# A change to a kernel

A Trainium2 kernel in Tile. Each change is traced through the code before it is run; then its result is given, and at the end why.

## The inputs

From the reference program:

~~~python
D_MODEL = 1024
BATCH = 1
SEQ = 512
DEPTH = 1
D_MIX = D_MODEL
D_REC = D_MIX // 2
D_ATT = D_MIX - D_REC
N_LRU_BLOCKS = 8
LRU_BLOCK = D_REC // N_LRU_BLOCKS
LRU_C = 8.0
CONV_WIDTH = 4
HEAD_DIM = 64
N_HEADS = D_ATT // HEAD_DIM
DILATED_PATTERNS = ((128, 1), (512, 4), (2048, 16))
ROPE_THETA = 10000.0
NORM_EPS = 1e-6
NEG_INF = -1e30
D_IN_PROJ = 2 * D_REC + 4 * D_ATT
SPLIT_IDX = (D_REC, 2 * D_REC, 2 * D_REC + D_ATT, 2 * D_REC + 2 * D_ATT, 2 * D_REC + 3 * D_ATT)
GRID_W = 64
CTX_LEN = 256
N_BRANCH = 3
BRANCH_WIDTH = D_MODEL // 2
POOL_WINDOWS = (2, 4, 8, 16)
POOL_GROUPS = len(POOL_WINDOWS)
POOL_GROUP_DIM = BRANCH_WIDTH // POOL_GROUPS
DIFF_HEAD_DIM = 64
DIFF_HEADS = BRANCH_WIDTH // (2 * DIFF_HEAD_DIM)
DIFF_V_DIM = 2 * DIFF_HEAD_DIM
DIFF_QK_WIDTH = DIFF_HEADS * 2 * DIFF_HEAD_DIM
DIFF_V_WIDTH = DIFF_HEADS * DIFF_V_DIM
ROPE_AXIS_FREQS = DIFF_HEAD_DIM // 4
Q_BLOCK = 128
RWKV_HEAD = 64
RWKV_HEADS = BRANCH_WIDTH // RWKV_HEAD
DECAY_LORA = 64
def setup_inputs(seed=0):
    out = dict(first_inputs(seed))
    for name, value in second_inputs(seed + 1).items():
        if name != "x":
            out[name + "_2"] = value
    return out
def setup_inputs(seed=0):
    import zlib
    import numpy as np
    out = dict(_drawn_inputs(seed))
    spreads = {}
    factors = {'conv_b': 3.531,
     'b_rg_a': 8.0,
     'b_rg_x': 8.0,
     'norm1_g_2': 4.24,
     'norm2_g_2': 3.234,
     'pool_scale_2': 3.405,
     'q_norm_g_2': 8.0,
     'k_norm_g_2': 8.0,
     'lambda_qk_2': 4.548,
     'subln_g_2': 27.596,
     'decay_w2_2': 6.55,
     'aaa_a0_2': 2.711,
     'aaa_a2_2': 3.628,
     'k_k_2': 22.417,
     'k_a_2': 3.399,
     'gn_w_2': 43.028,
     'gn_b_2': 64.0}
    for name, (base, spread) in spreads.items():
        noise = np.random.default_rng([zlib.crc32(name.encode()), seed]).standard_normal(out[name].shape)
        drawn = base * np.exp(spread * noise) if base else spread * noise
        out[name] = jnp.asarray(drawn.astype(out[name].dtype))
    for name, factor in factors.items():
        out[name] = (out[name] * factor).astype(out[name].dtype)
    return out
~~~

## The kernel

This version passes the check below. Parts that the changes do not touch are left out, as marked.

~~~python
import math
from contextlib import ExitStack
import numpy as np
import concourse.bass as bass
import concourse.tile as tile
from concourse import mybir
F32 = mybir.dt.float32
F32R = mybir.dt.float32r
I32 = mybir.dt.int32
AF = mybir.ActivationFunctionType
ALU = mybir.AluOpType
AX = mybir.AxisListType
PSUM = bass.MemoryType.PSUM
# ... lines 14 to 18 left out
_VEC = [
    ("c", 8), ("c_2", 8), ("c_ctx_2", 8), ("norm_pre", 8), ("conv_w", 16), ("conv_b", 4),
    ("b_rg_a", 4), ("b_rg_x", 4), ("lru_lambda", 4), ("norm_rec", 4), ("norm_att", 4),
    ("norm1_g_2", 8), ("norm2_g_2", 8), ("pool_scale_2", 4), ("subln_g_2", 1),
    ("shift_mu_2", 30), ("decay_w0_2", 8), ("aaa_a0_2", 8), ("k_k_2", 4), ("k_a_2", 4),
    ("r_k_2", 4), ("gn_w_2", 4), ("gn_b_2", 4), ("b_ada", 24), ("b_ada_2", 48),
# ... lines 25 to 31 left out
def _consts():
# ... lines 33 to 37 left out
    def add(name, a):
# ... lines 39 to 42 left out
        groups[g].append(a)
# ... lines 44 to 103 left out
def _pack(inputs):
    f = {k: np.asarray(v) for k, v in inputs.items()}
    cols = []
    for name, w in _VEC:
        v = f[name].reshape(-1, 128)
        assert v.shape[0] == w, (name, v.shape)
        cols.append(v.T)
# ... lines 111 to 118 left out
    A = {}
# ... lines 120 to 130 left out
    A["ctx"] = f["ctx_2"][0]
    A["w_ada_2"] = f["w_ada_2"][0]
    A["bada_2r"] = f["b_ada_2"]
# ... lines 134 to 144 left out
        A[n] = f[n + "_2"][0]
    return {k: np.ascontiguousarray(v) for k, v in A.items()}
class K:
    pass
def build(tc, A, out, dbg=None, upto=99):
    with ExitStack() as ctx:
        _build(ctx, tc, A, out, dbg, upto)
def _build(ctx, tc, A, out, dbg, upto):
    nc = tc.nc
    V, SC, GP, PE, SY = nc.vector, nc.scalar, nc.gpsimd, nc.tensor, nc.sync
    cp = ctx.enter_context(tc.tile_pool(name="cp", bufs=1))
    wctx = ctx.enter_context(ExitStack())
    hp = wctx.enter_context(tc.tile_pool(name="hp", bufs=1, side="right"))
    kp = ctx.enter_context(tc.tile_pool(name="kp", bufs=1))
    dp = ctx.enter_context(tc.tile_pool(name="dp", bufs=1, space=DRAM))
    cur = {}
    def weights(name, bufs, side):
        if cur.get("wctx"):
            cur["wctx"].close()
            cur["wctx"] = None
        if bufs:
            cur["wctx"] = ctx.enter_context(ExitStack())
            cur["wp"] = cur["wctx"].enter_context(tc.tile_pool(name=name, bufs=1, side=side))
            cur["wb"] = bufs
    weights("wp", 4, "right")
    def subpool(name, nb):
        if cur.get("sub"):
            cur["sub"].close()
            cur["sub"] = None
        if nb is None:
            return
        cur["sub"] = ctx.enter_context(ExitStack())
        cur["bp"] = cur["sub"].enter_context(tc.tile_pool(name=name, bufs=1))
        NB.clear()
        NB.update(nb)
    def scope(name, nb):
        subpool(None, None)
        if cur.get("ctx"):
            cur["ctx"].close()
            cur["ctx"] = None
        if nb is None:
            return
        cur["ctx"] = ctx.enter_context(ExitStack())
        cur["bp"] = cur["ctx"].enter_context(tc.tile_pool(name=name, bufs=1))
        NB.clear()
        NB.update(nb)
    NB = {}
    scope("b1", {"t2": 28, "t4": 8, "t1": 5})
    PB = {}
    def psum(name, bufs):
        if "pctx" in cur:
            cur["pctx"].close()
        cur["pctx"] = ctx.enter_context(ExitStack())
        cur["pp"] = cur["pctx"].enter_context(tc.tile_pool(name=name, bufs=1, space=PSUM))
        PB.clear()
        PB.update(bufs)
    psum("pp", {"mm": (3, 512), "aux": (3, 512), "big": (1, 1024)})
    def t2(name, dt=F32, w=512, tag="t2"):
        return cur["bp"].tile([128, w], dt, tag=tag, name=name, bufs=NB[tag])
    def ht(name, w=512):
        return hp.tile([128, w], F32R, tag="h", name=name, bufs=16)
    def sm(name, w=16, dt=F32):
        return cp.tile([128, w], dt, tag="s%d" % w, name=name, bufs=9)
    def ps(name, tag="mm"):
        return cur["pp"].tile([128, PB[tag][1]], F32, tag=tag, name=name, bufs=PB[tag][0])
    def dump(name, ap, r0=0, c0=0):
        if dbg is not None and name in dbg:
# ... lines 212 to 223 left out
    def vv(name):
        o, w = _VOFF[name]
        return vec[:, o:o + w]
    ident = cc("ident")
    nhalf = cc("nhalf")
    def load_chunk(w, c0, kt=8, name="w", nw=128, k0=0):
        raw = cur["wp"].tile([128, kt, nw], F32, tag="raw", name=name + "r", bufs=cur["wb"])
        SY.dma_start(raw, w.rearrange("(k p) n -> p k n", p=128)[:, k0:k0 + kt, c0:c0 + nw])
        return raw
    def split_chunk(raw, name="w"):
        kt, nw = raw.shape[1], raw.shape[2]
        hi = cur["wp"].tile([128, kt, nw], F32R, tag="hi", name=name + "h", bufs=cur["wb"])
        lo = cur["wp"].tile([128, kt, nw], F32R, tag="lo", name=name + "l", bufs=cur["wb"])
        SC.activation(hi, raw, AF.Copy)
        GP.tensor_tensor(lo, raw, hi.bitcast(F32), ALU.subtract)
# ... lines 239 to 243 left out
    def silu_cols(dst, src, tmp):
        SC.activation(tmp, src, AF.Tanh, scale=0.5)
        V.scalar_tensor_tensor(dst, tmp, 1.0, src, op0=ALU.add, op1=ALU.mult)
        V.tensor_scalar(dst, dst, 0.5, None, op0=ALU.mult)
    def rsq(ss, n, k, name):
        r = sm(name)
        V.tensor_scalar(r[:, :n], ss, 1.0 / k, EPS, op0=ALU.mult, op1=ALU.add)
        GP.tensor_tensor(r[:, :n], r[:, :n], nhalf[:, :n], ALU.pow)
        return r
    def mod_steps(w, st, v0, name, then):
        rr = []
        for c in range(4):
            r = t2(name, w=256, tag="t1")
            p = ps(name + "p", "mm")
            for kh in range(2):
                raw = load_chunk(w, v0 * 1024 + c * 256, kt=4, name=name + "w%d" % c, nw=256, k0=4 * kh)
                for g in range(4):
                    PE.matmul(p[32 * g:32 * g + 32, 0:256], st[:, 4 * kh + g, :], raw[:, g, :],
                              start=(kh == 0), stop=(kh == 1), tile_position=(0, 32 * g))
            SC.activation(r, p[:, 0:256], AF.Copy)
            rr.append(r)
            if c == 3:
                then(rr)
            yield
    def mod_rows(w, st, v0, name):
        res = []
        for _ in mod_steps(w, st, v0, name, res.extend):
            pass
        return res
    fill = []
    def step(n=1):
        while n and fill:
            try:
                next(fill[0])
                n -= 1
            except StopIteration:
                fill.pop(0)
    def row_cols(rr, name, bias, n=1):
        p = ps(name + "p", "mm")
        for k in range(8):
            PE.matmul(p[:, k * n:(k + 1) * n], rr[k // 2][:, 128 * (k % 2):128 * (k % 2 + 1)], cc("sel8")[:, :n],
                      start=True, stop=True)
        o = sm(name)
        for j in range(n):
            V.tensor_tensor(o[:, 8 * j:8 * j + 8], p[:, :8 * n].rearrange("p (k r) -> p r k", r=n)[:, j, :], bias,
                            ALU.add)
        return o
    def row_dram(rr, name, bias, mul=None, scale=None):
        o = dp.tile([1, 1024], F32, name=name)
        for h in range(4):
            hs_ = slice(256 * h, 256 * (h + 1))
            b, m = t2(name + "b", w=256, tag="t1"), t2(name + "m", w=256, tag="t1")
            SY.dma_start(b[0:1], bias[:, hs_])
            p = ps(name + "p", "mm")
            PE.matmul(p[0:1, :256], cc("sel8")[:, 0:1], rr[h], start=True, stop=True)
            V.tensor_tensor(m[0:1], p[0:1, :256], b[0:1], ALU.add)
            if mul is not None:
                SY.dma_start(b[0:1], mul[:, hs_])
                V.tensor_tensor(m[0:1], m[0:1], b[0:1], ALU.mult)
            if scale is not None:
                V.tensor_scalar(m[0:1], m[0:1], scale, None, op0=ALU.mult)
            SY.dma_start(o[:, hs_], m[0:1])
        return o
    def stationary(name, srcs):
        st = cp.tile([128, 8, 32], F32, tag="st", name=name, bufs=2)
# ... lines 309 to 322 left out
    def mod_T(xs, gs, sh, name, out):
        n = len(xs) * 128
        hs = []
        for f in range(8):
            p = ps(name + "T%d" % f, "aux")
# ... lines 328 to 333 left out
            (V if f % 2 else GP).tensor_tensor(l, h32[:, :n], h.bitcast(F32), ALU.subtract)
            hs.append((h, l))
        return hs
    def hl(src, name, w=512):
# ... lines 338 to 345 left out
    for i in range(4):
        t = t2("x%d" % i, w=1024, tag="t4")
        SY.dma_start(t, A["x"][128 * i:128 * (i + 1), :])
        xt.append(t)
    st1 = stationary("st1", [vv("c")])
    norm_rows(xt, "h1")
    r_sc = mod_rows(A["w_ada"], st1, 1, "m1sc")
    c_sc = row_cols(r_sc, "c_sc", vv("b_ada")[:, 8:16])
    r_sh = mod_rows(A["w_ada"], st1, 0, "m1sh")
    c_sh = row_cols(r_sh, "c_sh", vv("b_ada")[:, 0:8])
    gs1 = sm("gs1")
    V.scalar_tensor_tensor(gs1[:, :8], c_sc[:, :8], 1.0, vv("norm_pre"), op0=ALU.add, op1=ALU.mult)
    bp = cur["bp"]
# ... lines 359 to 372 left out
    for q, (dst, ph) in enumerate(((COS, 0.25), (SIN, 0.0))):
        kk = t2("kk%d" % q)[:, :128].rearrange("p (i r) -> p i r", i=4)
        V.tensor_scalar(kk, ang, 1.0 / TWO_PI, ph, op0=ALU.mult, op1=ALU.add)
        V.tensor_scalar(kk, kk, MAGIC, None, op0=ALU.add)
        V.tensor_scalar(kk, kk, MAGIC, None, op0=ALU.subtract)
        r = t2("rr%d" % q)[:, :128].rearrange("p (i r) -> p i r", i=4)
# ... lines 379 to 413 left out
    def rope(src, cos, sin, name):
        a = t2(name + "a")
        o = t2(name + "o")
        GP.tensor_tensor(o.rearrange("p (h r) -> p h r", r=64), src.rearrange("p (h r) -> p h r", r=64),
# ... lines 418 to 423 left out
    def to_feat(toks, name, n=4):
        res = []
        for f in range(4):
            p = ps(name + "T", "aux")
# ... lines 428 to 431 left out
            res.append(o)
# ... lines 433 to 439 left out
    st2 = stationary("st2", [vv("c_2"), vv("c_ctx_2")])
    gs2 = kp.tile([128, 8], F32, name="gs2")
    gsc = kp.tile([128, 8], F32, name="gsc")
    sh2 = kp.tile([128, 16], F32, name="sh2")
    W2D = {}
    def then_gate(rr):
        W2D["gp"] = row_dram(rr, "gpD", A["badar"][:, 2048:3072], mul=A["npost"])
    def then_sc2(rr):
        m = row_cols(rr, "m2scc", vv("b_ada_2")[:, 8:16], 2)
        V.scalar_tensor_tensor(gs2, m[:, :8], 1.0, vv("norm1_g_2"), op0=ALU.add, op1=ALU.mult)
        V.scalar_tensor_tensor(gsc, m[:, 8:16], 1.0, vv("norm1_g_2"), op0=ALU.add, op1=ALU.mult)
    def then_sh2(rr):
        V.tensor_copy(sh2, row_cols(rr, "m2shc", vv("b_ada_2")[:, 0:8], 2))
    fill.append(mod_steps(A["w_ada_2"], st2, 1, "m2sc", then_sc2))
    fill.append(mod_steps(A["w_ada_2"], st2, 0, "m2sh", then_sh2))
    fill.append(mod_steps(A["w_ada"], st1, 2, "m1gt", then_gate))
# ... lines 456 to 458 left out
    for ft in range(4):
        po = ps("po", "big")[:, :512]
        for e in range(2):
            rows = slice(64 * e, 64 * e + 64)
            pts = []
            for i in range(4):
                n = 128 * (i + 1)
                p = ps("ps", "aux")
# ... lines 467 to 471 left out
                P = t2("aP")
                SC.activation(P[:, :n], T[:, :n], AF.Exp, bias=st[:, 0:1], accum_out=st[:, 1:2])
                V.reciprocal(st[:, 2:3], st[:, 1:2])
                V.tensor_scalar(P[:, :n], P[:, :n], st[:, 2:3], None, op0=ALU.mult)
                pts.append(P)
            for j in range(4):
                pt = ps("pT", "aux")
# ... lines 479 to 487 left out
        SC.activation(y, po, AF.Copy, scale=0.5)
        yb.append(y)
        step(3)
    W2 = A["w_in_2"]
    qkg = kp.tile([128, 128], F32, name="qkg")
# ... lines 493 to 517 left out
    mu = vv("shift_mu_2")
    cmu = kp.tile([128, 15], F32, name="cmu")
    V.tensor_tensor(cmu, mu[:, 0:15], mu[:, 15:30], ALU.add)
    V.tensor_scalar(cmu, cmu, -1.0, 1.0, op0=ALU.mult, op1=ALU.add)
    def shift(dstt, p, n, col):
        SC.activation(dstt, p, AF.Copy, scale=cmu[:, col:col + 1])
# ... lines 524 to 532 left out
    lb = kp.tile([128, 16], F32, name="lb")
    V.tensor_scalar(lb[:, 0:8], vv("decay_w0_2"), 0.5, None, op0=ALU.mult)
    V.tensor_scalar(lb[:, 8:16], vv("aaa_a0_2"), 0.5, None, op0=ALU.mult)
    ka2 = kp.tile([128, 8], F32, name="ka2")
    V.tensor_scalar(ka2[:, 0:4], vv("k_a_2"), 0.5, None, op0=ALU.mult)
    V.tensor_scalar(ka2[:, 4:8], vv("k_a_2"), -0.5, 1.0, op0=ALU.mult, op1=ALU.add)
    def rw_prep(hs, n, ch0, lat, ptag):
# ... lines 540 to 547 left out
        def lora(w_, x_, d, f, b0, name):
# ... lines 549 to 551 left out
            th = t2(name)
            SC.activation(th[:, :n], pz[:, :n], AF.Tanh, scale=0.5, bias=lb[:, b0 + 4 * d + f:b0 + 4 * d + f + 1])
            return th
        wa = []
        def dst(b, p):
# ... lines 557 to 560 left out
            wa.append(t)
        for b in range(2):
            proj_feat(W2, R0 + 1536 + 128 * b, hs, n // 128, lambda _, p: dst(b, p), nw=128)
            yield
        for d in range(2):
            for f in range(4):
                th = lora(dw2, wa[0], d, f, 0, "thw")
                spill(kbD[d][:, chs, 2, f, :], th[:, :n])
            yield
        for hf in range(2):
            def dst(b, p):
# ... lines 572 to 575 left out
                SC.activation(rn, k, AF.Square, scale=vv("k_k_2")[:, f:f + 1])
# ... lines 577 to 581 left out
                V.scalar_tensor_tensor(rn, k, vv("k_k_2")[:, f:f + 1], rn, op0=ALU.mult, op1=ALU.mult)
                kk = rn
                spill(kkD[:, chs, f, :], kk)
                for d in range(2):
# ... lines 586 to 589 left out
                    GP.tensor_tensor(tha, tha, k, ALU.mult)
# ... lines 591 to 594 left out
            for b in range(2):
                proj_feat(W2, R0 + 512 + 256 * hf + 128 * b, hs, n // 128, lambda _, p: dst(b, p), nw=128)
                yield
        for hf in range(2):
# ... lines 599 to 612 left out
            for b in range(2):
                proj_feat(W2, R0 + 1024 + 256 * hf + 128 * b, hs, n // 128, lambda _, p: dst(b, p), nw=128)
                yield
        if not lat:
            return
        for hf in range(2):
# ... lines 619 to 623 left out
            for b in range(2):
                proj_feat(W2, R0 + 256 * hf + 128 * b, hs, n // 128, lambda _, p: dst(b, p), nw=128)
                yield
    def rw_gate(hs):
        gw2 = t2("gw2")
        SY.dma_start(gw2, A["gw2"])
        def dst(b, p):
            gl = t2("gl")
            shift(gl, p, S, 14)
            SC.activation(gl, gl, AF.Tanh, scale=0.5)
            V.tensor_scalar(gl, gl, 1.0, None, op0=ALU.add)
            for f in range(4):
                pg = ps("pgt", "mm")
                PE.matmul(pg, gw2[:, 128 * f:128 * (f + 1)], gl, start=True, stop=True)
                g_ = t2("g_")
                SC.activation(g_, pg, AF.Copy, scale=0.5)
                SY.dma_start(gD[:, f, :], g_)
        proj_feat(W2, 2048 + 1792, hs, 4, dst, nw=128)
    def ctx_steps():
        xc = []
        for i in range(2):
            t = t2("xc%d" % i, w=1024, tag="t4")
            SY.dma_start(t, A["ctx"][128 * i:128 * (i + 1), :])
            xc.append(t)
# ... lines 648 to 651 left out
        yield
        kc = tok_tiles(W2, 1024, "kc", hc, 2)
        yield
# ... lines 655 to 659 left out
        for f, o in enumerate(to_feat(kc, "kcT", 2)):
            h, l = hl(o[:, :C], "kcs", C)
# ... lines 662 to 665 left out
        yield
        yield from rw_prep(hc, C, 0, False, "aux")
    NC = (5, 0, 99)
    cx = ctx_steps()
    def cstep(n=1):
        for _ in range(n):
            next(cx, None)
    step(99)
    cstep(1)
    def feat_tiles(w, c0, name, hs, n, post):
        res = [None] * 4
        for hf in range(2):
            def dst(b, p):
                res[2 * hf + b] = post(2 * hf + b, p)
            proj_feat(w, c0 + 256 * hf, hs, n, dst)
        return res
    def conv(t, p):
        cw, cb = vv("conv_w"), vv("conv_b")
# ... lines 684 to 693 left out
    lam = vv("lru_lambda")
# ... lines 695 to 711 left out
    V.tensor_scalar(hb_[:, 0:4], vv("b_rg_a"), 0.5, None, op0=ALU.mult)
    V.tensor_scalar(hb_[:, 4:8], vv("b_rg_x"), 0.5, None, op0=ALU.mult)
# ... lines 714 to 717 left out
    for t in range(4):
        pr = ps("pr", "aux")
        PE.matmul(pr, wrg[:, t, :], xa[t], start=True, stop=True)
        r_ = t2("lr")
        SC.activation(r_, pr, AF.Tanh, bias=hb_[:, t:t + 1], scale=0.5)
        pi = ps("pi", "aux")
        PE.matmul(pi, wrg[:, 4 + t, :], xa[t], start=True, stop=True)
        i_ = t2("li")
        SC.activation(i_, pi, AF.Tanh, bias=hb_[:, 4 + t:5 + t], scale=0.5)
# ... lines 727 to 732 left out
        V.scalar_tensor_tensor(i_, i_, 1.0, xa[t], op0=ALU.add, op1=ALU.mult)
        la.append(a_)
        li.append(i_)
    SC.activation(lm, lm, AF.Sqrt, scale=-0.25)
    def silu_post(name):
        def post(t, p):
            th = t2(name + "th")
            SC.activation(th, p, AF.Tanh, scale=0.5)
            o = t2(name + "%d" % t)
            V.scalar_tensor_tensor(o, th, 1.0, p, op0=ALU.add, op1=ALU.mult)
            return o
        return post
    ga = feat_tiles(A["w_in"], 512, "ga", h1, 4, silu_post("ga"))
    ya = []
    for t in range(4):
        V.tensor_tensor(li[t], li[t], lm[:, t], ALU.mult)
        y = t2("ya%d" % t)
        V.tensor_tensor_scan(y, la[t], li[t], 0.0, op0=ALU.mult, op1=ALU.add)
        V.scalar_tensor_tensor(y, y, 0.5, ga[t], op0=ALU.mult, op1=ALU.mult)
        ya.append(y)
        dump("ya", y, 128 * t)
    def gate_b(t, p):
        th = t2("gbth")
        SC.activation(th, p, AF.Tanh, scale=0.5)
        V.scalar_tensor_tensor(th, th, 1.0, p, op0=ALU.add, op1=ALU.mult)
        GP.tensor_tensor(yb[t], yb[t], th, ALU.mult)
        dump("yb", yb[t], 128 * t)
    feat_tiles(A["w_in"], 2560, "gb", h1, 4, gate_b)
    def tok_ss(ys, name):
        p = ps(name + "p", "aux")
# ... lines 763 to 772 left out
    for f in range(8):
        src, g = (ya[f], vv("norm_rec")[:, f:f + 1]) if f < 4 else (yb[f - 4], vv("norm_att")[:, f - 4:f - 3])
        V.tensor_scalar(src, src, g, None, op0=ALU.mult)
        yhl.append(hl(src, "y%d" % f))
    cstep(NC[0])
    mix = [t2("mix%d" % i, w=1024, tag="t4") for i in range(4)]
    for cch in range(4):
        hh = halves(A["w_out"], 256 * cch)
        for i in range(4):
# ... lines 782 to 788 left out
            SC.activation(m, pa[:, :256], AF.Copy, scale=ra[:, i:i + 1])
# ... lines 790 to 792 left out
    SY.dma_start(GPB, W2D["gp"].to_broadcast([128, 1024]))
# ... lines 794 to 799 left out
    for i in range(4):
# ... lines 801 to 803 left out
        GP.tensor_tensor(mix[i], x0, mix[i], ALU.add)
# ... lines 805 to 810 left out
    weights("wp1", 3, "right")
    psum("pp2", {"mm": (2, 512), "aux": (4, 512), "big": (1, 1024)})
    scope("b2a", {})
    rp = cur["bp"]
# ... lines 815 to 826 left out
    def w1(name, shape=(4, 64), bufs=1, dt=F32):
        return rp.tile([128] + list(shape), dt, tag=name, name=name, bufs=bufs)
    def bc(ap, sh):
        return ap.to_broadcast(sh)
    XV, TT, SI = [], [], {}
    for i in range(2):
        XV.append(rp.tile([128, 2, 4, 128], F32, name="XV%d" % i))
        TT.append(rp.tile([128, 2, 4, 64], F32, name="TT%d" % i))
        GP.memset(XV[i], 0.0)
        GP.memset(TT[i], 0.0)
    for d in range(2):
        for e in range(2):
            t = rp.tile([128, 4, 64], F32, name="SI%d%d" % (d, e))
            GP.memset(t, 0.0)
# ... lines 841 to 843 left out
    def ph_a(d, c, s, AMB):
# ... lines 845 to 853 left out
        GP.memset(cs[:, :, 0:1] if d == 0 else cs[:, :, 64:65], 0.0)
# ... lines 855 to 860 left out
        SC.activation(ep, cs, AF.Exp, scale=-CW)
        em = w1("em")
        SC.activation(em, cs[:, :, o0:o0 + 64], AF.Exp, scale=CW)
        dec = w1("dec", (4, 1), 7)
        GP.tensor_copy(dec, ep[:, :, 64:65] if d == 0 else ep[:, :, 0:1])
        AR = w1("AR", (4, 2, 64), 6)
        GP.tensor_tensor(AR[:, :, 0, :], kr[:, 0], ep[:, :, d:d + 64], ALU.mult)
# ... lines 868 to 881 left out
        pb = ps("ptb", "big")
        for f in range(4):
            for e, rows in par:
                PE.transpose(pb[:, 512 * e + 64 * f:512 * e + 64 * f + 64],
                             BK[rows, f].rearrange("p a t -> p (a t)"), ident[rows, rows])
        for e in range(2):
            SC.activation(AMB[:, e, s, :, 128:192], pb[:, 512 * e:512 * e + 256].rearrange("p (f t) -> p f t", f=4),
                          AF.Copy, scale=sgn[:, e:e + 1])
# ... lines 890 to 911 left out
    def ph_b(d, chs, sts, AMB, bi):
# ... lines 913 to 929 left out
        pa, pz = ps("pta", "aux"), ps("pz0", "aux")
# ... lines 931 to 945 left out
        pi = ps("pi", "aux")
# ... lines 947 to 965 left out
        for s in range(2):
            px = ps("px", "aux")
# ... lines 968 to 994 left out
        for c in chs:
            s = c - c0
            W, dec = WW[s], sts[s][1]
            pc_ = ps("pch", "aux")
            for f in range(4):
                PE.matmul(pc_[E0, 256 + 64 * f:320 + 64 * f], W[:, 0, f, 64:128], S_e[:, f, :], start=True, stop=True,
                          tile_position=(0, 0))
                PE.matmul(pc_[E1, 256 + 64 * f:320 + 64 * f], W[:, 1, f, 64:128], S_o[:, f, :], start=True, stop=True,
                          tile_position=(0, 64))
            if lat:
                for f in range(4):
                    PE.matmul(pc_[E0, 64 * f:64 * f + 64], S_e[:, f, :], W[:, 0, f, 0:64], start=True, stop=True,
                              tile_position=(0, 0))
                    PE.matmul(pc_[E1, 64 * f:64 * f + 64], S_o[:, f, :], W[:, 1, f, 0:64], start=True, stop=True,
                              tile_position=(0, 64))
            pn4 = pc_[:, 256:512].rearrange("p (f t) -> p f t", f=4)
            V.tensor_tensor(S_e[E0], pn4[E0], bc(dec[E0], [64, 4, 64]), ALU.mult)
            V.tensor_tensor(S_o[E1], pn4[E1], bc(dec[E1], [64, 4, 64]), ALU.mult)
            if lat:
                yt = w1("yt", (4, 64), 2)
                SC.activation(yt, pc_[:, 0:256].rearrange("p (f t) -> p f t", f=4), AF.Copy)
# ... lines 1016 to 1027 left out
    def batch(n):
# ... lines 1029 to 1032 left out
        pend.append((n, (d, chs, sts, AMB, n % 4)))
# ... lines 1034 to 1036 left out
    lp = rw_prep(h2, S, 4, True, "mm")
    for n in range(4):
        batch(n)
        for _ in range(LPN[n]):
            next(lp, None)
    for _ in lp:
        pass
# ... lines 1044 to 1054 left out
    qp = cur["bp"]
    load_cst("3", qp)
    def gate_steps():
        for n in range(3):
            for j in range(8):
                def dst(b, p):
                    th = t2("mth")
                    SC.activation(th, p, AF.Tanh, scale=0.5)
                    SY.dma_start(thD[:, n, j, :], th)
# ... lines 1064 to 1072 stand in the diff
                  qkg.rearrange("p (u t r) -> p u t r", u=4, t=2)[:, :, ::-1, :])
    for j, nm in enumerate(("q", "k")):
        g = qkg[:, 64 * j:64 * j + 64]
        c2_, s2_ = (cc(z).rearrange("p (i r) -> p i r", i=4) for z in ("cos2", "sin2"))
        cg, sg = (c2_, s2_) if j else (qp.tile([128, 4, 64], F32, name=z + nm) for z in ("cg", "sg"))
# ... lines 1078 to 1081 left out
    def t1(name, w=256):
        return t2(name, w=w, tag="t1")
    for nm, c0, db in (("q", 512, "ql"), ("k", 1024, "kl")):
        for hf in range(2):
            res = [None] * 4
            def dst(i, p):
# ... lines 1088 to 1098 left out
                GP.tensor_tensor(o.rearrange("p (h r) -> p h r", r=64), t.rearrange("p (h r) -> p h r", r=64),
# ... lines 1100 to 1102 left out
                                    t.rearrange("p (h u t r) -> p h u t r", u=2, t=2, r=16)[:, :, u, ::-1, :],
                                    sg[:, 32 * u:32 * u + 32].rearrange("p (t r) -> p t r", t=2)[:, None]
                                    .to_broadcast([128, 4, 2, 16]), ALU.mult)
                V.tensor_tensor(o, o, a, ALU.add)
                if dbg is not None and db in dbg:
# ... lines 1108 to 1114 stand in the diff
                    PE.transpose(p[:, 128 * i:128 * (i + 1)], res[i][:, 128 * f:128 * (f + 1)], ident)
                h, l = t2("dqh", F32R), t2("dql", F32R)
                SC.activation(h, p, AF.Copy)
                V.tensor_tensor(l, p, h.bitcast(F32), ALU.subtract)
                if nm == "q":
# ... lines 1120 to 1147 stand in the diff
    def pool_post(g, p):
        w = (2, 4, 8, 16)[g]
        u = t2("plu", w=544, tag="tp")
        GP.memset(u[:, 0:9], 0.0)
        GP.memset(u[:, 521:529], 0.0)
# ... lines 1153 to 1161 left out
        gate(1)
        step(1)
        pm = ps("plm", "mm")
        PE.matmul(pm, plw[:, g, :], dd, start=True, stop=True)
        o = t2("plo")
        SC.activation(o, pm, AF.Copy, scale=vv("pool_scale_2")[:, g:g + 1])
# ... lines 1168 to 1181 stand in the diff
        return dq.tile([128] + list(shape), dt_, tag=name, name=name, bufs=bufs)
    lq = dt("dtmp", (512,), 3)
    SY.dma_start(lq[:, :256], A["lqk"].to_broadcast([128, 256]))
    lm = sm("lm")
    for j in range(2):
        V.scalar_tensor_tensor(lq[:, 256:320], lq[:, 128 * j:128 * j + 64], 1.0, lq[:, 128 * j + 64:128 * j + 128],
                               op0=ALU.mult, op1=ALU.mult, accum_out=lm[:, j:j + 1])
    SC.activation(lm[:, 2:4], lm[:, 0:2], AF.Exp)
    nlam = kp.tile([128, 1], F32, name="nlam")
    V.tensor_tensor(nlam, lm[:, 3:4], lm[:, 2:3], ALU.subtract)
# ... lines 1192 to 1202 stand in the diff
        SC.activation(h, src, AF.Copy)
        GP.tensor_tensor(l, src, h.bitcast(F32), ALU.subtract)
        return h, l
    mg = [t2("mg%d" % j) for j in range(8)]
    def merge(n, first=False):
        for c in range(4):
# ... lines 1209 to 1215 stand in the diff
                    mm3(pb, wh[:, k, 128 * b:128 * (b + 1)], wl_[:, k, 128 * b:128 * (b + 1)],
                        br[n][k][0], br[n][k][1], k == 0, k == 3)
                if first:
# ... lines 1219 to 1225 stand in the diff
            t = t2("brl")
            SY.dma_start(t, src[:, f, :])
            br[n].append(hl2(t, "b%d%d" % (n, f)))
    hs4 = cc("hsel").rearrange("p (f h) -> p f h", f=4)
    hb4 = cc("hbc").rearrange("p (f h) -> p f h", f=4)
    ys = []
    def rw_out1():
        SQ = []
        for f in range(4):
            y, y1 = t2("gy"), t2("gy1")
            SY.dma_start(y.rearrange("p (c t) -> p c t", t=64), yD[0][:, :, f, :])
# ... lines 1237 to 1250 stand in the diff
        V.tensor_scalar(rg[0:8], pq[0:8], 1.0 / 64, 64e-5, op0=ALU.mult, op1=ALU.add)
        SC.activation(rg[0:8], rg[0:8], AF.Sqrt)
        V.reciprocal(rg[0:8], rg[0:8])
        ys.append(rg)
        yield
# ... lines 1256 to 1262 stand in the diff
            V.tensor_scalar(t, t, vv("gn_w_2")[:, f:f + 1], vv("gn_b_2")[:, f:f + 1], op0=ALU.mult, op1=ALU.add)
            bo, g_, k0, k1 = t2("gbo"), t2("gg"), t2("gk0"), t2("gk1")
            SY.dma_start(bo.rearrange("p (c t) -> p c t", t=64), rD[:, 4:12, f, :])
            for e, rows in par:
                for d, kq in ((0, k0), (1, k1)):
# ... lines 1268 to 1293 stand in the diff
        qs = dt("qs", (2, 512), 2, F32R)
        ks, kl = dt("ks", (2, 768), 2, F32R), dt("kl", (2, 768), 2, F32R)
        v, vc_ = dt("v", (4, 128), 2), dt("vc", (2, 128), 2)
        hs_ = slice(128 * h, 128 * (h + 1))
        for t, s in ((qs, QS[:, h]), (ks, KS[:, h]), (kl, KL[:, h])):
            GP.dma_start(t, s)
# ... lines 1300 to 1302 left out
    def scores(h, i):
        qs, ks, kl = hd[h][:3]
        sl = slice(128 * i, 128 * (i + 1))
        pl = ps("dpl", "sc")
# ... lines 1307 to 1312 left out
    def soft(pl):
        st = sm("dst")
        V.tensor_reduce(st[:, 0:2], pl.rearrange("p (m n) -> p m n", m=2), axis=AX.X, op=ALU.max, negate=True)
        P = dt("P", (2, 768), 2)
        for m in range(2):
            SC.activation(P[:, m], pl[:, 768 * m:768 * m + 768], AF.Exp, bias=st[:, m:m + 1],
                          accum_out=st[:, 2 + m:3 + m])
        return st, P
    def diff(st, P):
        V.reciprocal(st[:, 4:6], st[:, 2:4])
        V.scalar_tensor_tensor(st[:, 6:7], st[:, 5:6], st[:, 2:3], nlam, op0=ALU.mult, op1=ALU.mult)
        V.scalar_tensor_tensor(P[:, 0], P[:, 1], st[:, 6:7], P[:, 0], op0=ALU.mult, op1=ALU.add)
    def values(h, i, st, P):
        v, vc_, at = hd[h][3:]
        a = P[:, 0]
        aT = dt("aT", (768,), 2)
        for j0, nj in ((0, 4), (4, 2)):
            pt = ps("dpt", "aux")
# ... lines 1331 to 1336 left out
        po = ps("dpo", "aux")
# ... lines 1338 to 1340 left out
        SC.activation(at[:, i, :], po[:, 0:128], AF.Copy, scale=st[:, 4:5])
    def finish(h):
        at = hd.pop(h)[5]
# ... lines 1344 to 1349 left out
        p = ps("attT", "aux")
        for i in range(4):
            PE.transpose(p[:, 128 * i:128 * (i + 1)], at[:, i, :], ident)
        o = dt("dtmp", (512,), 3)
        V.tensor_scalar(o, p, sub[:, :1], None, op0=ALU.mult)
# ... lines 1355 to 1361 stand in the diff
    cu = soft(pl)
    for n, (h, i) in enumerate(its):
        if i == 1 and h < 3:
            head(h + 1)
        if n < 15:
            pl = scores(*its[n + 1])
# ... lines 1368 to 1399 stand in the diff
    acc = []
    for i in range(4):
        t = op_.tile([128, 1024], F32, name="acc%d" % i)
        SY.dma_start(t, x1d[128 * i:128 * (i + 1), :])
        acc.append(t)
    for c in range(4):
        po2 = [ps("po2", "aux" if c % 2 else "mm") for _ in range(2)]
# ... lines 1407 to 1416 left out
        for i in range(4):
            t = t2("x2t")
            V.tensor_tensor(t[:, :256], po2[i // 2][:, 256 * (i % 2):256 * (i % 2) + 256],
                            m2b[:, 256 * c:256 * (c + 1)], ALU.mult)
            a = acc[i][:, 256 * c:256 * (c + 1)]
            V.tensor_tensor(a, a, t[:, :256], ALU.add)
    for i in range(4):
        dump("x2", acc[i], 128 * i)
# ... lines 1425 to 1432 stand in the diff
    ss = sm("mss")
    for i in range(4):
        scr = t2("msc", w=1024, tag="t4")
        SC.activation(scr, acc[i], AF.Square, accum_out=ss[:, i:i + 1])
    r3 = rsq(ss[:, :4], 4, D, "r3")
    xn, xh, xl = [], [], []
    for i in range(4):
# ... lines 1440 to 1445 left out
        xn.append(t)
        xh.append(h)
        xl.append(l)
    wr = bp.tile([128, 8, 36], F32, name="wr")
    SY.dma_start(wr, A["wr"].rearrange("(k p) n -> p k n", p=128))
    plg = ps("plg", "mm")
    for f in range(8):
        p = ps("xT", "aux")
# ... lines 1454 to 1456 left out
        V.tensor_scalar(t, p, gs3[:, f:f + 1], sh3[:, f:f + 1], op0=ALU.mult, op1=ALU.add)
# ... lines 1458 to 1468 left out
        V.tensor_reduce(mx, vals, axis=AX.X, op=ALU.max)
# ... lines 1470 to 1473 left out
        V.tensor_reduce(mn, ps_, axis=AX.X, op=ALU.min)
# ... lines 1475 to 1482 left out
    V.tensor_reduce(pgr, eg, axis=AX.X, op=ALU.add)
# ... lines 1484 to 1490 left out
    m1, o1 = first_max(ls, 8, "e1")
    l2_ = bp.tile([128, 4, 8], F32, name="l2_")
    V.scalar_tensor_tensor(l2_, o1, NEG, ls, op0=ALU.mult, op1=ALU.add)
    m2, o2 = first_max(l2_, 8, "e2")
    gt = bp.tile([128, 4, 4], F32, name="gt")
    V.tensor_tensor(gt[:, :, 0:1], m2, m1, ALU.subtract)
# ... lines 1497 to 1517 left out
    prk = ps("prk", "aux")
# ... lines 1519 to 1529 left out
    V.tensor_copy(cntf[:, 0:32], prk[:, 128:160])
    V.tensor_reduce(cntf[:, 32:33], cntf[:, 0:32], axis=AX.X, op=ALU.max)
    cnti = bp.tile([128, 33], I32, name="cnti")
    V.tensor_copy(cnti, cntf)
# ... lines 1534 to 1545 stand in the diff
                     else w[bass.ds(e, 1)].rearrange("o (k p) n -> p (o k) n", p=128)[:, 4 * q:4 * q + 4, c0:c0 + nc_])
        return t
    def gather(oh, n, name):
        hT = bp.tile([128, 8, 256], F32, tag="hTe", name=name, bufs=2)
        for f in range(8):
            p = ps("pg", "aux")
# ... lines 1552 to 1554 left out
            if f % 2:
                SC.activation(hT[:, f, :n], p[:, :n], AF.Identity, scale=gs3[:, f:f + 1], bias=sh3[:, f:f + 1])
            else:
                V.tensor_scalar(hT[:, f, :n], p[:, :n], gs3[:, f:f + 1], sh3[:, f:f + 1], op0=ALU.mult, op1=ALU.add)
        return hT
    def experts(es, hT, c0, tg, ohT):
# ... lines 1561 to 1563 left out
        pg = ps("peg", "mm")
# ... lines 1565 to 1569 left out
        pu = ps("peu", "mm")
# ... lines 1571 to 1574 left out
        th = t2("eth")
        SC.activation(th[R], pg[R], AF.Tanh, scale=0.5)
        V.scalar_tensor_tensor(th[R], th[R], 1.0, pg[R], op0=ALU.add, op1=ALU.mult)
        V.tensor_tensor(th[R], th[R], pu[R], ALU.mult)
        pt = ps("pet", "mm")
        m = 64 * n
        for f in range(4):
            PE.transpose(pt[:, m * f:m * (f + 1)], th[R, 128 * f:128 * (f + 1)], ident[R, R])
# ... lines 1583 to 1593 left out
        yh = bp.tile([128, 1024], F32R, tag="t4", name="yh", bufs=NB["t4"])
        yl = bp.tile([128, 1024], F32R, tag="t4", name="yl", bufs=NB["t4"])
# ... lines 1596 to 1599 left out
        GP.tensor_tensor(yl[R], y[R], yh[R].bitcast(F32), ALU.subtract)
        return yh, yl
    def slot_rows(oh, cols, es, name):
        p = ps("psl", "aux")
# ... lines 1604 to 1611 left out
        ohT = bp.tile([128, 512], F32R, tag="ohT", name=name + "ohT", bufs=2)
        V.tensor_scalar(ohT[R], tokrow[R], tg[R, 0:1], None, op0=ALU.is_equal)
        return tg, ohT
    def combine(parts):
        for i in range(4):
            for q in range(2):
                p = ps("pcb", "aux")
# ... lines 1619 to 1624 left out
    def onehots(r_i, n, name):
        oh = []
        for i in range(4):
            o = bp.tile([128, 256], F32R, tag="oh", name=name + "oh%d" % i, bufs=4)
            V.tensor_tensor(o[:, :64 * n].rearrange("p (e s) -> p e s", e=n), slot[:, None, :].to_broadcast([128, n, 64]),
                            r_i(i)[:, :, None].to_broadcast([128, n, 64]), ALU.is_equal)
            oh.append(o[:, :64 * n])
# ... lines 1632 to 1680 left out
def kernel(**inputs):
    import concourse.bacc as _bacc
    from concourse.bass_utils import run_bass_kernel_spmd as _run
    nc = _bacc.Bacc("TRN2", target_bir_lowering=False, num_devices=1)
    arrays, A = {}, {}
    for name, a in _pack(inputs).items():
        arrays["in_%s_dram" % name] = a
        A[name] = nc.dram_tensor("in_%s_dram" % name, a.shape, mybir.dt.from_np(a.dtype), kind="ExternalInput").ap()
# ... lines 1689 to 1693 left out
~~~

## The check

Each version is built for the chip and then run in the instruction-level simulator with its race detector on. The run must end, and the outputs must be finite and agree with the reference within bounds. A version can fail by a data race, a semaphore race, a deadlock, NaN or inf, wrong values, a read of memory that it has not written, or a refusal by the build. The simulator fills memory that was never written with NaN and refuses most reads of bytes that still belong to an earlier tile. Tile gives a tile its slot at its first write; tiles of one tag take their slots in the order in which the code first writes them, while other ready work may be reordered; a deadlock over slots is found when the kernel is built.

## Change 1, to the kernel above

~~~diff
--- before.py
+++ after.py
@@ -1064,9 +1064,28 @@
                 proj_feat(W2, 3968 + 1024 * n + 128 * j, h2, 4, dst, nw=128)
                 yield
     gates = gate_steps()
+    FG = (1, 4, 1, 0)
+    LG = 2
+    ngate = [0]
     def gate(n):
         for _ in range(n):
+            ngate[0] += 1
             next(gates, None)
+    gs3 = kp.tile([128, 8], F32, name="gs3")
+    sh3 = kp.tile([128, 8], F32, name="sh3")
+    def then_sc3(rr):
+        m = row_cols(rr, "m3scc", vv("b_ada_2")[:, 32:40])
+        V.scalar_tensor_tensor(gs3, m[:, :8], 1.0, vv("norm2_g_2"), op0=ALU.add, op1=ALU.mult)
+    def then_sh3(rr):
+        V.tensor_copy(sh3, row_cols(rr, "m3shc", vv("b_ada_2")[:, 24:32])[:, :8])
+    def then_m5(rr):
+        W2D["m5"] = row_dram(rr, "m5D", A["bada_2r"][:, 5120:6144])
+    def then_m2(rr):
+        W2D["m2"] = row_dram(rr, "m2D", A["bada_2r"][:, 2048:3072], scale=0.5)
+    fill.append(mod_steps(A["w_ada_2"], st2, 2, "m2g", then_m2))
+    fill.append(mod_steps(A["w_ada_2"], st2, 4, "m3sc", then_sc3))
+    fill.append(mod_steps(A["w_ada_2"], st2, 3, "m3sh", then_sh3))
+    fill.append(mod_steps(A["w_ada_2"], st2, 5, "m5", then_m5))
     tabs = {}
     sw = t2("sw", w=256, tag="t1")
     V.tensor_copy(sw[:, 0:128].rearrange("p (u t r) -> p u t r", u=4, t=2),
@@ -1108,7 +1127,7 @@
                     SY.dma_start(dbg[db][128 * i:128 * (i + 1), 256 * hf:256 * hf + 256], o)
                 res[i] = o
             proj_tok(W2, c0 + 256 * hf, h2, 4, dst)
-            gate(2)
+            gate(FG[0])
             for f in range(2):
                 p = ps("dqT", "mm")
                 for i in range(4):
@@ -1120,28 +1139,15 @@
                     spill_q(2 * hf + f, h, l)
                 else:
                     spill_k(2 * hf + f, h, l, slice(0, 512))
+            step(FG[1])
     for hf in range(2):
         def dst(i, p):
             t = t1("dv")
             SC.activation(t, p, AF.Copy)
             SY.dma_start(vD[:, i, 256 * hf:256 * hf + 256], t)
         proj_tok(W2, 1536 + 256 * hf, h2, 4, dst)
-        gate(2)
-    gs3 = kp.tile([128, 8], F32, name="gs3")
-    sh3 = kp.tile([128, 8], F32, name="sh3")
-    def then_sc3(rr):
-        m = row_cols(rr, "m3scc", vv("b_ada_2")[:, 32:40])
-        V.scalar_tensor_tensor(gs3, m[:, :8], 1.0, vv("norm2_g_2"), op0=ALU.add, op1=ALU.mult)
-    def then_sh3(rr):
-        V.tensor_copy(sh3, row_cols(rr, "m3shc", vv("b_ada_2")[:, 24:32])[:, :8])
-    def then_m5(rr):
-        W2D["m5"] = row_dram(rr, "m5D", A["bada_2r"][:, 5120:6144])
-    def then_m2(rr):
-        W2D["m2"] = row_dram(rr, "m2D", A["bada_2r"][:, 2048:3072], scale=0.5)
-    fill.append(mod_steps(A["w_ada_2"], st2, 2, "m2g", then_m2))
-    fill.append(mod_steps(A["w_ada_2"], st2, 4, "m3sc", then_sc3))
-    fill.append(mod_steps(A["w_ada_2"], st2, 3, "m3sh", then_sh3))
-    fill.append(mod_steps(A["w_ada_2"], st2, 5, "m5", then_m5))
+        gate(FG[2])
+        step(FG[3])
     plw = qp.tile([128, 4, 128], F32, name="plw")
     SY.dma_start(plw, A["pool_w"].rearrange("g c d -> c g d"))
     onesr = cc("ones")[:, 0:1].to_broadcast([128, 529])
@@ -1168,14 +1174,11 @@
         dump("pool", o, 128 * g)
         SY.dma_start(poD[:, g, :], o)
     feat_tiles(W2, 0, "pool", h2, 4, pool_post)
-    for _ in range(4):
-        gate(2)
-        step(3)
     step(99)
-    weights(None, 0, None)
-    wctx.close()
+    gate(24 - LG - ngate[0])
+    scope(None, None)
     dctx = ctx.enter_context(ExitStack())
-    dq = dctx.enter_context(tc.tile_pool(name="dq", bufs=1, side="right"))
+    dq = dctx.enter_context(tc.tile_pool(name="dq", bufs=1))
     br = {0: [], 1: [], 2: []}
     atD_ = dp.tile([128, 4, 512], F32, name="attD")
     def dt(name, shape, bufs, dt_=F32):
@@ -1192,11 +1195,8 @@
     V.tensor_scalar(nlam, nlam, -(0.8 - 0.6), None, op0=ALU.add)
     sub = sm("sub")
     V.tensor_scalar(sub[:, :1], vv("subln_g_2"), 1.0 - (0.8 - 0.6), None, op0=ALU.mult)
-    scope(None, None)
-    e1_ = ctx.enter_context(tc.tile_pool(name="ew1", bufs=1))
-    weights("wp2", 2, None)
     scope("b2b", {"t2": 32})
-    psum("pp3", {"sc": (1, 1536), "aux": (3, 512), "mg": (2, 512)})
+    psum("pp3", {"sc": (1, 1536), "aux": (3, 512), "mm": (2, 512)})
     load_cst("5", cur["bp"])
     def hl2(src, name):
         h, l = t2(name + "h", F32R), t2(name + "l", F32R)
@@ -1209,7 +1209,7 @@
             wh, wl_ = split_chunk(load_chunk(A["w_br"], 256 * c, kt=4, nw=256, k0=4 * n))
             for b in range(2):
                 j = 2 * c + b
-                pb = ps("pbr", "mg")
+                pb = ps("pbr")
                 th = t2("mth")
                 SY.dma_start(th, thD[:, n, j, :])
                 for k in range(4):
@@ -1219,7 +1219,7 @@
                     V.scalar_tensor_tensor(mg[j], th, 1.0, pb, op0=ALU.add, op1=ALU.mult)
                 else:
                     V.scalar_tensor_tensor(th, th, 1.0, pb, op0=ALU.add, op1=ALU.mult)
-                    GP.tensor_tensor(mg[j], mg[j], th, ALU.add)
+                    V.tensor_tensor(mg[j], mg[j], th, ALU.add)
                 yield
     def load_br(n, src):
         for f in range(4):
@@ -1237,14 +1237,14 @@
             SY.dma_start(y1.rearrange("p (c t) -> p c t", t=64), yD[1][:, :, f, :])
             GP.tensor_tensor(y, y, y1, ALU.add)
             dump("y", y, 128 * f)
-            pm = ps("pm", "mg")
+            pm = ps("pm")
             PE.matmul(pm, cc("bones"), y, start=True, stop=True)
             V.scalar_tensor_tensor(y, pm, -1.0 / 64, y, op0=ALU.mult, op1=ALU.add)
             SC.activation(y1, y, AF.Square)
             SQ.append(y1)
             ys.append(y)
             yield
-        pq = ps("pq", "mg")
+        pq = ps("pq")
         for f in range(4):
             PE.matmul(pq[0:8, :], hs4[:, f, :], SQ[f], start=(f == 0), stop=(f == 3))
         rg = t2("rg")
@@ -1256,7 +1256,7 @@
     def rw_out2():
         rg = ys[4]
         for f in range(4):
-            pb = ps("pgb", "mg")
+            pb = ps("pgb")
             PE.matmul(pb, hb4[0:8, f, :], rg[0:8], start=True, stop=True)
             t = ys[f]
             V.tensor_tensor(t, t, pb, ALU.mult)
@@ -1268,26 +1268,23 @@
                     SY.dma_start(kq[rows].rearrange("p (c t) -> p c t", t=64), kbD[d][rows, 4:12, 1 - e, f, :])
             GP.tensor_tensor(k0, k0, k1, ALU.add)
             V.scalar_tensor_tensor(bo, bo, vv("r_k_2")[:, f:f + 1], k0, op0=ALU.mult, op1=ALU.mult)
-            pc_ = ps("pcf", "mg")
+            pc_ = ps("pcf")
             PE.matmul(pc_, cc("bones"), bo, start=True, stop=True)
             SY.dma_start(k1, vFD[:, f, :])
             V.tensor_tensor(bo, k1, pc_, ALU.mult)
             SY.dma_start(g_, gD[:, f, :])
-            GP.tensor_tensor(t, t, bo, ALU.add)
+            V.tensor_tensor(t, t, bo, ALU.add)
             GP.tensor_tensor(t, t, g_, ALU.mult)
             dump("rwo", t, 128 * f)
             br[2].append(hl2(t, "b2%d" % f))
             yield
+    def rw():
+        yield from rw_out1()
+        yield from rw_out2()
     def post():
-        m0, g1 = merge(0, True), rw_out1()
-        for _ in range(5):
-            next(g1)
+        for _ in gates:
             yield
-            next(m0)
-            yield
-        for _ in m0:
-            yield
-        yield from rw_out2()
+        yield from merge(0, True)
         yield from merge(2)
     hd = {}
     def head(h):
@@ -1355,7 +1352,7 @@
         dump("att2", o, 128 * h)
         SY.dma_start(atD_[:, h, :], o)
     its = [(h, i) for h in range(4) for i in range(4)]
-    side = post()
+    side, side2 = post(), rw()
     load_br(0, poD)
     head(0)
     pl = scores(0, 0)
@@ -1368,32 +1365,36 @@
         diff(*cu)
         if n < 15:
             nx = soft(pl)
-        next(side, None)
-        if n % 2:
+        next(side2, None)
+        if n >= 1:
             next(side, None)
         values(h, i, *cu)
         cu = nx
         if i == 3:
             finish(h)
+    for _ in side2:
+        pass
     for _ in side:
         pass
+    weights(None, 0, None)
+    wctx.close()
+    cur["e1"] = ctx.enter_context(tc.tile_pool(name="ew1", bufs=1, side="right"))
+    cur["op"] = ctx.enter_context(tc.tile_pool(name="op", bufs=1, side="right"))
+    weights("wp2", 2, "right")
     load_br(1, atD_)
     for _ in merge(1):
         pass
     if upto <= 4:
         return
-    dctx.close()
     psum("pp4", {"mm": (2, 512), "aux": (4, 512), "big": (1, 1024)})
-    op_ = ctx.enter_context(tc.tile_pool(name="op", bufs=1, side="right"))
-    mctx = ctx.enter_context(ExitStack())
-    mp = mctx.enter_context(tc.tile_pool(name="mp", bufs=1, side="right"))
+    op_ = cur["op"]
     mhl = []
     for j in range(8):
-        h, l = (mp.tile([128, 512], F32R, name="mg%s%d" % (z, j)) for z in "hl")
+        h, l = (t2("mg%s%d" % (z, j), F32R) for z in "hl")
         SC.activation(h, mg[j], AF.Copy)
         V.tensor_tensor(l, mg[j], h.bitcast(F32), ALU.subtract)
         mhl.append((h, l))
-    m2b = mp.tile([128, 1024], F32, name="m2b")
+    m2b = dt("P", (2, 768), 2).rearrange("p m n -> p (m n)")[:, 0:1024]
     SY.dma_start(m2b, W2D["m2"].to_broadcast([128, 1024]))
     M5 = op_.tile([128, 1024], F32, name="M5")
     SY.dma_start(M5, W2D["m5"].to_broadcast([128, 1024]))
@@ -1425,8 +1426,8 @@
     if upto <= 5:
         return
     scope(None, None)
+    dctx.close()
     weights(None, 0, None)
-    mctx.close()
     scope("b3", {"t2": 4, "t4": 5})
     bp = cur["bp"]
     load_cst("4", bp)
@@ -1534,12 +1535,12 @@
     CAP = 64
     slot = cc("slot")
     tokrow = cc("tokrow")
-    wcnt, E1N, E2N = [0], 4, 7
+    wcnt, E1N, E2N = [0], 3, 8
     def w8(name, e, w, q, rows, c0=0, nc_=512):
         n = wcnt[0] % (E1N + E2N)
         wcnt[0] += 1
         if n < E1N:
-            t = e1_.tile([128, 4, 512], F32, tag="ew", name=name, bufs=E1N)
+            t = cur["e1"].tile([128, 4, 512], F32, tag="ew", name=name, bufs=E1N)
         else:
             t = bp.tile([128, 4, 512], F32, tag="ew", name=name, bufs=E2N)
         SY.dma_start(t, w[e].rearrange("(k p) n -> p k n", p=128)[:, 4 * q:4 * q + 4, c0:c0 + nc_] if isinstance(e, int)
~~~

### Trace

1. The hunks, in order.
- Hunk 1: adds `FG`, `LG`, the counter `ngate`; moves `gs3`, `sh3`, the `then_*` callbacks and four `fill.append(mod_steps(...))` ahead of the q/k loop (tags "t1", "mm", "raw").
- Hunks 2, 3: `gate(2)` becomes `gate(1)`; `step(4)` closes each q/k half; `step(0)` follows each v half.
- Hunk 4: the tail loop becomes `gate(24 - LG - ngate[0])`; weights "wp1" and `hp` stay open; `scope(None, None)` moves up; `dq` leaves the right side.
- Hunk 5: "ew1" and "wp2" open later; PSUM tag "mg" becomes "mm".
- Hunks 6 to 9: `ps` default tag; two adds move from GP to V; `rw()` is new; `post()` runs gates, `merge(0)`, `merge(2)`.
- Hunks 10, 11: two generators in the attention loop; pools reopened before `merge(1)`; `mhl` on "t2"; `m2b` on tag "P".
- Hunks 12, 13: `dctx.close()` moves later; `E1N, E2N = 3, 8`.

2. Gate count. Are all 24 slices of `thD` written before `merge` reads them? The q/k loop gives 4, the v loop 2, `pool_post` 4 through the printed `gate(1)`: `ngate` = 10. The argument is evaluated once: 24 − 2 − 10 = 12, so 22 are done. The last two are n = 2, j = 6 and 7. `for _ in gates: yield` runs them at trips n = 1 and n = 2 of the attention loop, before any `merge`. Only `merge(2)` reads them. `h2` and the weight pool stay alive until `wctx.close()` after the loop. The PSUM tag inside `proj_feat` is left out; "mm" and "aux" both exist in "pp3".

3. Order of `side` and `side2`. Is `br[2]` filled when `merge(2)` indexes it? `rw_out1` yields 5 times (n = 0 to 4) and `rw_out2` 4 times (n = 5 to 8). `side` advances at n = 1 to 15: gates at n = 1, 2; `merge(0, True)` j = 0 to 7 at n = 3 to 10; `merge(2)` j = 0 to 4 at n = 11 to 15, and j = 5 to 7 after the loop. `br[2]` holds four pairs from n = 8, three trips early. `mg[j]` is first written at n = 3 + j and added to at n = 11 + j.

4. Tag "t1" under `step(4)`. Each `mod_steps` has four yields; the fourth `next` runs `then(rr)`. So each `step(4)` runs one whole generator, and the next call pops it without spending a count. `step(4)` stands after the `for f` loop, where `res[i]` have been read by the transposes. A generator holds four `r` tiles plus `b` in `row_dram`, counted in code order, the peak it had when `step(3)` ran it to `then`. `sw` is also "t1"; its readers and the `NB` of this scope are left out. `gs3`, `sh3`, `W2D["m2"]`, `W2D["m5"]` are written earlier than before, and their reads come later.

5. Live "t2" tiles in "b2b", 32 slots. Does the new interleaving exceed them? Before the loop `load_br(0)` leaves 8 live tiles.
- n = 0 to 2: `y`, `y1` per trip, gate `th` transient: 14 after n = 2.
- n = 3: two more, plus `mg0`: 17.
- n = 4: `rg` in, four `SQ` out, `mg1`: 8 + 4 + 1 + 2 = 15.
- n = 5: `bo, g_, k0, k1` and `h, l` give a peak of 21; `t` is released; with `mg2`: 17.
- n = 6, 7, 8: each nets +2; the peak at n = 8 is 21 + 6 = 27; afterwards `rg` is gone: 8 + 8 + 6 = 22.
- n = 10: 24 plus `th`; then `br[0]` is released.
- `load_br(1)`: 8 `mg` + 8 + `brl`.
- `mhl`: 16 new tiles while `mg[j]` drain; at most 24.
The count stays under 32. `load_cst("5", ...)` is left out.

6. First-write order in that tag. Tiles get slots at first write, in code order, and every release above depends only on instructions written earlier. `mg` tiles created early take no slot until n = 3 + j. With peak 27, no first write waits on a later instruction.

7. PSUM. "pp3": "sc" 1536 fp32 = 3 banks, "aux" 3, "mm" 2: 8 banks, as before. In each step of `side2` and `side`, `pm`, `pq`, `pb`, `pc_` are written and read before the `yield`, so no "mm" tile lives across steps. `V.tensor_tensor(mg[j], mg[j], th, ...)` and `V.tensor_tensor(t, t, bo, ...)` take full 128-partition SBUF tiles, both starting at partition 0, which meets the same-quadrant rule in the Trainium skill, "VectorE: DVE Perf Modes". Their neighbour on V writes `th` or `bo`; the tile dependency orders it.

8. Pool nesting. Left side: `dq` opens after `scope(None, None)`, then "b2b"; the close is `scope(None, None)` then `dctx.close()`, reverse order. Right side: `hp`, then "wp1"; closed by `weights(None, 0, None)` then `wctx.close()`; then "ew1", "op", "wp2", and "wp2" closes first. `scope` closes any subpool before its own pool. `merge(0)` finishes inside the attention loop and `merge(2)` in `for _ in side`, both before "wp1" closes.

9. SBUF during attention, per partition. "b2b": 32 × 2 = 64 KiB. `dq`: `dtmp` 6, `qs` 8, `ks` 12, `kl` 12, `v` 4, `vc` 2, `P` 12, `aT` 6 = 62 KiB, plus `at` (left out). `hp`: 16 × 2 = 32 KiB. "wp1": three tags × 3 slots; `kt=4, nw=256` and `kt=8, nw=128` are 4 KiB, which gives 36 KiB; `kt=8, nw=256` would give 72 KiB. The passing version held "ew1" 32 + "wp2" 24 = 56 KiB here; the new one holds 32 + 36 = 68 KiB, 12 KiB more. Printed sum: 194 KiB. The Trainium skill, "SBUF — State Buffer", gives about 208 KiB usable. That leaves 14 KiB for `cp`, `kp`, `at` and constants at the smaller size. The chunk shapes of `halves` and `proj_tok` are left out, so the total cannot be formed.

10. SBUF after the loop. "ew1" 3 × 8 = 24, "op" `M5` 4 + `acc` 16 = 20, "wp2" 24 at 4 KiB chunks: 68 KiB, equal to what `hp` and "wp1" free. With `dq` and "b2b": 194 KiB again. The match indicates the same budget in both phases. In "b3" the passing version held 32 + 56 = 88 KiB of "ew" slots; now 24 + 64 = 88 KiB, with 11 slots in the rotation either way.

11. `m2b`. It is a new tile of tag "P", shape (2, 768), flattened to 1536 contiguous columns, of which 0:1024 are written by `SY.dma_start(m2b, ...)`. Reads are `m2b[:, 256 * c:256 * (c + 1)]`, up to column 1024. Both earlier `P` tiles are released by `values` at n = 14, 15, and `dq` stays open until after the last read.

12. Weighing. No printed line gives a missing write, a slot cycle or an illegal operand. The open risk is space: 194 KiB plus unprinted pools against about 208 KiB, which would be a refusal at build. A slot cycle on "t1" under an unprinted count ranks second. The riskiest new access is `merge(2)` reading `br[2]` and `thD[:, 2, 6:8, :]`, closed by `next(side2, None)` on every trip and by `for _ in gates: yield` at the head of `post`. The forecast is a pass, with a refusal for space the likeliest failure.

Verdict before the run: it passes the check (chance of passing: 60 in 100).

### Result

The version passed the check.

## Why change 1 passed

A near version deadlocked:

~~~text
DeadlockException: Deadlock detected!
Tile dra_9976 (needed by I-9978, InstTensorTensor from kernel.py::1118) is waiting for a slot of tag 't1' of pool 'b2q' (bufs=7); all of that tag's slots are held by dk_9965, dro_9852, dro_9893, dro_9934, dro_9975, m2g_9513, m2g_9764.
Tile dqT_10047 (needed by I-10048, InstMatmult from kernel.py::1132) is waiting for a slot of tag 'mm' of pool 'pp2' (bufs=2); all of that tag's slots are held by dqT_10030, m2gp_10016.
Tile wr_10362 (needed by I-10363, InstDMACopy from kernel.py::231) is waiting for a slot of tag 'raw' of pool 'wp1' (bufs=3); all of that tag's slots are held by m2gw3r_10276, m2gw3r_10282, wr_10356.
[cut]
~~~

From that version to this one (the hunks that bear on the fault; 14 others are left out):

~~~diff
--- before.py
+++ after.py
@@ -1065,7 +1065,10 @@
                 yield
     gates = gate_steps()
-    FG = (1, 1, 1, 2)
+    FG = (1, 4, 1, 0)
+    LG = 2
+    ngate = [0]
     def gate(n):
         for _ in range(n):
+            ngate[0] += 1
             next(gates, None)
     gs3 = kp.tile([128, 8], F32, name="gs3")
@@ -1126,5 +1129,4 @@
             proj_tok(W2, c0 + 256 * hf, h2, 4, dst)
             gate(FG[0])
-            step(FG[1])
             for f in range(2):
                 p = ps("dqT", "mm")
@@ -1138,4 +1140,5 @@
                 else:
                     spill_k(2 * hf + f, h, l, slice(0, 512))
+            step(FG[1])
     for hf in range(2):
         def dst(i, p):
~~~

The tightest place is tag "t1", which the q/k loop now shares with `mod_steps`. The message gives it 7 slots. A generator keeps its `r` tiles until `then(rr)` at `c == 3`. A q/k half needs six slots at its last tile: `dk`, four `dro`, `dra`.

The near version ran `step(1)` per half, so two `m2g` tiles were carried into the first k half: 1 + 4 + 2 = 7 held, and `dra_9976` is the eighth. It is likely the `a` of `V.tensor_tensor(o, o, a, ALU.add)`. The transposes that free `dro_9975` need that sum; the other three `dro` still have to be read into `dqT_10047`, which waits for an "mm" slot held by `dqT_10030`, which needs that sum too, and `m2gp_10016`; and the `m2g` tiles wait for two more `r` tiles of the same tag. The "raw" wait likely follows from this.

Here `FG[1]` is 4 and `step(FG[1])` stands after the `for f` loop. The transposes, which wait on no "t1" slot, release `res`; then one whole generator runs with four `r` plus, in `row_dram`, `b`, five slots counted in code order, and carries nothing into the next half. Either edit alone would need at least eight, counted in code order: `step(4)` before the transposes, 4 + 4; `step(1)` after them, 6 + 2 (neither run).

The rule, that tiles alive together must fit the tag's slots, comes from the code and the message. Such a deadlock gives no program. The pass settles nothing about the chip.

The trace in hindsight. Step 4 decided it: one whole generator per `step(4)`, placed after the transposes. It rested on a left-out slot count; the message gives 7 against a need of 6.

Step 1 miscounts the hunks. The diff has 14: "Hunks 6 to 9" are 6 to 10, "Hunks 10, 11" are 11, 12, and "Hunks 12, 13" are 13, 14. The counts of steps 2, 3, 5, 7, 9, 10 and 11 recount correctly.

Steps 2, 5 and 7 leaned on the unprinted `proj_feat`; steps 9 and 10 on unprinted chunk shapes, and "the same budget" was a guess. The pass settles space and both slot counts. Step 12 ranked "t1" second, where the near version broke.

To carry over. When a generator that keeps tiles across its yields is interleaved into a loop that uses the same pool tag, add the tiles it holds at each resume point to the loop's own peak and compare the sum with the tag's `bufs`. Check both the step count and where the step stands relative to the loop's last readers.
